# A change to a kernel

A Trainium2 kernel in Tile for eight cores. Each change is traced through the code before it is run; then its result is given, and at the end why.

## The inputs

From the reference program:

~~~python
D_MODEL = 1024
BATCH = 1
SEQ = 256
DEPTH = 2
GRID_W = 64
CTX_LEN = 256
F_GROUPS = 4
F_DIM = 64
F_WIDTH = F_GROUPS * F_DIM
A_HEADS = 4
A_DH = 64
A_DV = 2 * A_DH
A_QK_WIDTH = A_HEADS * 2 * A_DH
A_WIDTH = A_HEADS * A_DV
Q_BLOCK = 128
ROPE_BASE = 10000.0
G_GROUPS = 4
G_DIM = 64
G_WIDTH = G_GROUPS * G_DIM
CHUNK = 128
MIX_WIDTH = F_WIDTH + A_WIDTH + G_WIDTH
IN_COLS = F_WIDTH + 2 * A_QK_WIDTH + A_WIDTH + 2 * G_WIDTH
COL_SPLITS = [F_WIDTH, F_WIDTH + A_QK_WIDTH, F_WIDTH + 2 * A_QK_WIDTH, F_WIDTH + 2 * A_QK_WIDTH + A_WIDTH]
N_EXPERTS = 16
N_EXPERT_GROUPS = 4
EXPERTS_PER_GROUP = N_EXPERTS // N_EXPERT_GROUPS
TOP_K = 2
D_EXPERT = 512
LN_EPS = 1e-5
RMS_EPS = 1e-5
DEEPNORM_ALPHA = (2 * DEPTH) ** 0.25
DEEPNORM_BETA = (8 * DEPTH) ** -0.25
kernel_name = "hybrid_fourier_diffattn_sgu_moe_dit"
_drawn_inputs = setup_float32
def setup_float32(seed: int = 0) -> dict:
    key = jax.random.key(0)
    ks = jax.random.split(key, 22)
    D = D_MODEL
    f32 = jnp.float32
    def nrm(k, shape, scale):
        return jax.random.normal(k, shape, f32) * scale
    return {
        "x": nrm(ks[0], (BATCH, SEQ, D), 1.0),
        "c": nrm(ks[1], (BATCH, D), 1.0),
        "ctx": nrm(ks[2], (BATCH, CTX_LEN, D), 1.0),
        "c_ctx": nrm(ks[3], (D,), 1.0),
        "w_ada": nrm(ks[4], (DEPTH, D, 6 * D), 0.5 * D ** -0.5),
        "b_ada": nrm(ks[5], (DEPTH, 6 * D), 0.02),
        "w_in": nrm(ks[6], (DEPTH, D, IN_COLS), D ** -0.5),
        "w_fourier": nrm(ks[7], (DEPTH, F_GROUPS, F_DIM, F_DIM), F_DIM ** -0.5),
        "diff_lambda": nrm(ks[8], (DEPTH, 4, A_DH), 0.1),
        "diff_subln": 1.0 + nrm(ks[9], (DEPTH, A_DV), 0.02),
        "sgu_ln_g": 1.0 + nrm(ks[10], (DEPTH, G_WIDTH), 0.02),
        "sgu_ln_b": nrm(ks[11], (DEPTH, G_WIDTH), 0.02),
        "sgu_w": nrm(ks[12], (DEPTH, G_GROUPS, CHUNK, CHUNK), CHUNK ** -0.5),
        "sgu_b": 1.0 + nrm(ks[13], (DEPTH, G_GROUPS, CHUNK), 0.02),
        "w_out": nrm(ks[14], (DEPTH, MIX_WIDTH, D), DEEPNORM_BETA * MIX_WIDTH ** -0.5),
        "ln_g": 1.0 + nrm(ks[15], (DEPTH, 2, D), 0.02),
        "ln_b": nrm(ks[16], (DEPTH, 2, D), 0.02),
        "w_router": nrm(ks[17], (D, N_EXPERTS), D ** -0.5),
        "router_bias": nrm(ks[18], (N_EXPERTS,), 0.01),
        "moe_w1": nrm(ks[19], (DEPTH, N_EXPERTS, D, D_EXPERT), D ** -0.5),
        "moe_w3": nrm(ks[20], (DEPTH, N_EXPERTS, D, D_EXPERT), D ** -0.5),
        "moe_w2": nrm(ks[21], (DEPTH, N_EXPERTS, D_EXPERT, D), DEEPNORM_BETA * D_EXPERT ** -0.5),
    }
def setup_float32(seed=0):
    import zlib
    import numpy as np
    out = dict(_drawn_inputs(seed))
    spreads = {}
    factors = {'b_ada': 2.833,
     'diff_lambda': 8.0,
     'diff_subln': 25.701,
     'sgu_ln_g': 44.147,
     'sgu_ln_b': 36.405,
     'sgu_b': 38.259}
    for name, (base, spread) in spreads.items():
        noise = np.random.default_rng([zlib.crc32(name.encode()), seed]).standard_normal(out[name].shape)
        drawn = base * np.exp(spread * noise) if base else spread * noise
        out[name] = jnp.asarray(drawn.astype(out[name].dtype))
    for name, factor in factors.items():
        out[name] = (out[name] * factor).astype(out[name].dtype)
    return out
def setup_inputs():
    return {k: jnp.asarray(v).astype(jnp.bfloat16) for k, v in setup_float32(0).items()}
~~~

## The kernel

This version passes the check below. Parts that the changes do not touch are left out, as marked.

~~~python
import math
import numpy as np
import ml_dtypes
from concourse import mybir
import concourse.bass as bass
F32 = mybir.dt.float32
BF = mybir.dt.bfloat16
A = mybir.AluOpType
AF = mybir.ActivationFunctionType
X = mybir.AxisListType.X
GROUPS = [list(range(8))]
# ... lines 12 to 18 stand in the diff
        "w_ada": (None, None, SHARD),
        "b_ada": (None, SHARD),
# ... lines 21 to 24 left out
def _consts():
    bf = ml_dtypes.bfloat16
    ident = np.eye(128, dtype=np.float32)
# ... lines 28 to 51 left out
    cs = np.zeros((128, 2, 256), np.float32)
# ... lines 53 to 65 left out
    disp = np.zeros((128, 6, 128), np.float32)
    p = np.arange(128)
    for i, T in enumerate((64, 32)):
        same = (p[:, None] // T) == (p[None, :] // T)
# ... lines 70 to 73 left out
def kernel(tc, ins, outs):
    nc = tc.nc
    V, S, G, P = nc.vector, nc.scalar, nc.gpsimd, nc.tensor
# ... lines 77 to 81 left out
    pid = nc.partition_id()
# ... lines 83 to 86 left out
    cp = es.enter_context(tc.sbuf_pool(name="const", bufs=1))
# ... lines 88 to 90 left out
    sp = es.enter_context(tc.psum_pool(name="pss", bufs=1))
    tp = es.enter_context(tc.psum_pool(name="pst", bufs=2))
    def dma(out, in_, gate=None, q=None):
        d = (q or nc.sync).dma_start(out=out, in_=in_)
        if gate is not None:
            tc.add_manual_dep(d.ins, gate.ins.name,
# ... lines 97 to 99 left out
    def sdma(out, in_):
        return dma(out, in_, q=nc.scalar)
    def mm(out, lhsT, rhs, start, stop):
        return P.matmul(out, lhsT, rhs, start=start, stop=stop)
    def interleaved(items):
        o, w, r = items[0][:3]
        first = mm(o, w, r, True, False)
        with tc.issue_after(first.ins):
            for i, it in enumerate(items[1:]):
                mm(it[0], it[1], it[2], False, i == len(items) - 2)
    def bank(dt=F32):
        return pp.tile([128, 512], F32, name="bank")
    S.preload_act_table_set("natural_log_exp_and_others")
# ... lines 113 to 123 stand in the diff
        w = ins["w_ada"][l].rearrange("(a p) f -> p a f", p=128)
        for k in range(2):
            dma(t[:, k * 4:(k + 1) * 4], w[:, k * 4:(k + 1) * 4], gate)
        return t
    wada0 = ada_load(0)
    xr = ap.tile([128, 4, 1024], BF, name="xr", tag="b8", bufs=4)
    dma(xr[:, 0:2, :], ins["x"][0].rearrange("(c p) d -> p c d", p=128))
    dma(xr[:, 2:4, :], ins["ctx"][0].rearrange("(c p) d -> p c d", p=128))
    def win_load(l):
        t = wp.tile([128, 8, 832], BF, name="win")
        w = ins["w_in"][l].rearrange("(a p) f -> p a f", p=128)
        def keys(gate=None):
            dma(t[:, :, 192:320], w[:, :, bass.ds(768 + hh * 128, 128)], gate)
        def rest(gate=None):
            dma(t[:, :, 64:192], w[:, :, bass.ds(256 + hh * 128, 128)], gate)
            dma(t[:, :, 448:704], w[:, :, 2048:2304], gate)
            dma(t[:, :, 704:832], w[:, :, bass.ds(1792 + ss * 128, 128)], gate)
            dma(t[:, :, 320:448], w[:, :, bass.ds(1280 + hh * 128, 128)], gate)
            dma(t[:, :, 0:64], w[:, :, bass.ds(hh * 64, 64)], gate)
        return t, keys, rest
# ... lines 144 to 146 left out
    sdma(tab[:], tab_d[bass.ds(ss, 1), :, :].rearrange("o p f -> (o p) f"))
    cs = tab[:, 0:512].rearrange("p (k t) -> p k t", k=2)
    csq = tab[:, 512:768].rearrange("p (k t) -> p k t", k=2)
    def gdma(out, in_):
# ... lines 151 to 160 stand in the diff
        dma(ta[:], w[256:768, :].rearrange("(a p) f -> p a f", p=128), gate)
        ts = wp.tile([128, 2, 1024], BF, name="wos")
        dma(ts[:], w[768:1024, :].rearrange("(a p) f -> p a f", p=128), gate)
        tf = wp.tile([64, 4, 1024], BF, name="wof")
        dma(tf[:], w[0:256, :].rearrange("(a p) f -> p a f", p=64), gate)
        return ta, ts, tf
    def w1_load(l, e, gate):
        t = wp.tile([128, 8, 512], BF, name=f"w1_{e}")
        dma(t[:], ins["moe_w1"][l, e].rearrange("(a p) f -> p a f", p=128), gate)
        return t
    def w3_load(l, e, gate):
        t = wp.tile([128, 8, 512], BF, name=f"w3_{e}")
        dma(t[:], ins["moe_w3"][l, e].rearrange("(a p) f -> p a f", p=128), gate)
        return t
    def w2_load(l, e, gate):
        t = wp.tile([128, 4, 1024], BF, name=f"w2_{e}")
        dma(t[:], ins["moe_w2"][l, e].rearrange("(a p) f -> p a f", p=128), gate)
        return t
# ... lines 179 to 186 stand in the diff
    S.activation(cth[:], tps[:, 0:16], AF.Exp, scale=-1.0)
    V.tensor_scalar(cth[:], cth[:], 1.0, None, A.add)
# ... lines 189 to 205 stand in the diff
        interleaved([(ps[:, i * 2:i * 2 + 2], wada[:, k, i * 128:(i + 1) * 128], cact[:, :, k], k == 7)
                     for kh in range(2) for i in range(6) for k in range(kh * 4, kh * 4 + 4)])
        ms = ap.tile([128, 6, 2], F32, name=f"ms{l}")
        gate_ms[0] = V.tensor_tensor(ms[:], ps[:, 0:12].rearrange("p (i s) -> p i s", s=2),
# ... lines 210 to 222 left out
    dft = cp.tile([128, 2, 2, 128], BF, name="dft")
    dlr = cp.tile([128, 2, 4, 64], BF, name="dlr")
    wrb = cp.tile([128, 8, 16], BF, name="wrb")
    rbb = cp.tile([128, 16], BF, name="rbb")
# ... lines 227 to 232 stand in the diff
        late_dma(gln[:, :, 1, :], ins["sgu_ln_b"][:, bass.ds(ss * 128, 128)].unsqueeze(0).to_broadcast([128, 2, 128]))
        for gg in range(2):
            late_dma(bsb[gg * 64:(gg + 1) * 64, :, :],
# ... lines 236 to 260 stand in the diff
        s2 = ap.tile([128, 8, 2], F32, name=f"s2_{l}")
        V.tensor_scalar(s2[:], md[:, 4], 1.0, None, A.add)
        a2 = ap.tile([128, 8, 2], F32, name=f"a2_{l}")
        V.tensor_tensor(a2[:], s2[:], lng[:, l, 0, :].unsqueeze(2).to_broadcast([128, 8, 2]), A.mult)
        b2 = ap.tile([128, 8, 2], F32, name=f"b2_{l}")
        V.tensor_tensor(b2[:], s2[:], lnb[:, l, 0, :].unsqueeze(2).to_broadcast([128, 8, 2]), A.mult)
        V.tensor_tensor(b2[:], b2[:], md[:, 3], A.add)
        return s1, a2, b2
# ... lines 269 to 286 stand in the diff
    wrf = cp.tile([128, 8, 16], F32, name="wrf")
    rbf = cp.tile([128, 16], F32, name="rbf")
    def late_prep():
        dl2 = cp.tile([128, 2, 2, 64], F32, name="dl2")
        dlv = dlr[:].rearrange("p l (a b) d -> p l a b d", a=2)
        for l in range(2):
            V.tensor_tensor(dl2[:, l], dlv[:, l, :, 0, :], dlv[:, l, :, 1, :], A.mult)
        dls = cp.tile([128, 4], F32, name="dls")
        V.tensor_reduce(dls[:], dl2[:].rearrange("p l a d -> p (l a) d"), X, A.add)
        S.activation(dls[:], dls[:], AF.Exp)
        for l in range(2):
            li = 0.8 - 0.6 * math.exp(-0.3 * l)
            V.scalar_tensor_tensor(nlam[:, l:l + 1], dls[:, 2 * l + 1:2 * l + 2], -li, dls[:, 2 * l:2 * l + 1],
                                   A.add, A.subtract)
        G.tensor_copy(wrf[:], wrb[:])
        G.tensor_copy(rbf[:], rbb[:])
    def prep_l(l):
        ps = bank()
# ... lines 305 to 311 stand in the diff
    def a2a(dst, src):
        with tc.collective(replica_groups=GROUPS, shared_outs=[dst], sems=1) as c:
# ... lines 314 to 375 stand in the diff
                eb = ap.tile([128, 2, 512], BF, name=f"e{st}", tag=f"at{st}")
                ls = ap.tile([128, 2], F32, name=f"ls{st}")
                es = []
                for c in range(2):
                    sps = sp.tile([128, 512], F32, name="sps", bufs=2)
# ... lines 381 to 400 stand in the diff
            zps = zb = None
            for st, (nk, k0, ls, es) in enumerate(pieces):
                V.reciprocal(ls[:], ls[:])
# ... lines 404 to 413 left out
                if st == 0:
# ... lines 415 to 417 left out
                    for ci in range(2 * ns):
                        mm(zps[:, ci * 128:(ci + 1) * 128], fT[:, ci * 128:(ci + 1) * 128], ccw[:, l, :], True, True)
                    zb = ap.tile([128, 4, 128], BF, name="zb")
                    S.copy(zb[:, 0:2 * ns, :].rearrange("p a b -> p (a b)"), zps[:, 0:nf])
# ... lines 422 to 430 stand in the diff
                    mm(ops[:, st * 128:(st + 1) * 128], vb[:, o0 + kt, :], aT[:, kt, :], kt == 0, kt == n - 1)
            sq = ap.tile([128, 256], BF, name="osq")
            S.activation(sq[:, 0:nq], ops[:, 0:nq], AF.Square)
# ... lines 434 to 448 left out
            V.tensor_tensor(vnb[:], vn[:], gln[:, l, 1, :], A.add)
            mps = sp.tile([128, 512], F32, name="sps", bufs=2)
# ... lines 451 to 456 stand in the diff
            for st in range(ns):
                V.scalar_tensor_tensor(snd_a[:, :, st * 16:(st + 1) * 16],
                                       ops[:, st * 128:(st + 1) * 128].rearrange("p (r j) -> p r j", j=16),
# ... lines 460 to 472 left out
        return rcv_s, rcv_a
    def bcm(t, T):
# ... lines 475 to 481 stand in the diff
            S.activation(zz[:, hs, 1, :], z[:, hs], AF.Square)
            S.copy(zz[:, hs, 0, :], z[:, hs])
        ps = bank()
        for dt in range(8):
            mm(ps[:, 0:2 * T], on1024, zz[:, dt, :, :].rearrange("p a t -> p (a t)"), dt == 0, dt == 7)
        sq = ap.tile([128, T], F32, name="lsq", tag="lsq")
# ... lines 488 to 502 stand in the diff
        z = ap.tile([128, 8, T], F32, name="z", tag="qz")
        for hf in range(2):
            hs = slice(hf * 4, hf * 4 + 4)
            zh = z[:, hs].rearrange("p a (s t) -> p a s t", s=ns)
            res_gate[0] = V.tensor_tensor(zh, mmps[:, hs].rearrange("p a (s t) -> p a s t", s=ns),
                                          g[:, hs, 0:ns].unsqueeze(3).to_broadcast([128, 4, ns, n]), A.mult)
# ... lines 509 to 515 stand in the diff
        ps = bank()
        o = ps[:, 0:8 * T].rearrange("p (a t) -> p a t", a=8)
        rcv_s, rcv_a = rcv
# ... lines 519 to 526 left out
        for m in range(8):
            mc = slice(m * 128, (m + 1) * 128)
            for g in range(4):
                items.append((o[:, m, :], wof[:, g, mc],
                              rcv_s[0:64, 2 * g:2 * g + 2, 16:16 + fa].rearrange("p c (s j) -> p s c j", j=16)))
            for q in range(2):
# ... lines 533 to 556 stand in the diff
        with tc.collective(replica_groups=GROUPS, shared_outs=[htok[:]], sems=1) as c:
# ... lines 558 to 566 stand in the diff
        V.reciprocal(sc[:], sc[:])
        sel = ap.tile([128, 16], F32, name="sel")
        V.tensor_tensor(sel[:], sc[:], rbf[:], A.add)
# ... lines 570 to 576 left out
        gs = ap.tile([128, 4], F32, name="gs")
        gs2 = ap.tile([128, 4], F32, name="gs2")
        V.tensor_tensor(gs[:], hv_[:, :, 0], hv_[:, :, 1], A.add)
        V.tensor_tensor(gs2[:], mv_[:, :, 0], mv_[:, :, 1], A.max)
# ... lines 581 to 588 stand in the diff
        V.max(t8[:], sel[:])
        mk = ap.tile([128, 16], BF, name="mk")
        V.tensor_scalar(mk[:], sel[:], t8[:, 1:2], None, A.is_ge)
        nmk = ap.tile([128, 16], F32, name="nmk")
        V.tensor_scalar(nmk[:], sel[:], t8[:, 1:2], 10000.0, A.is_lt, A.mult)
# ... lines 594 to 600 stand in the diff
        V.reciprocal(gm[:], gm[:])
        gsd = ap.tile([128, 8, 6], F32, name=f"gsd{l}", tag="gsd")
        V.tensor_scalar(gsd[:, :, 0:2], gsel[:].rearrange("p (d e) -> p d e", e=2), gm[:, 0:1], None, A.mult)
        V.tensor_tensor(gsd[:, :, 2:4], nmk[:].rearrange("p (d e) -> p d e", e=2),
# ... lines 605 to 612 stand in the diff
        per = 8 // nb
        iota = disp[:, 4:6, :].rearrange("p a b -> p (a b)")
        cap = 192 if ns == 2 else 128
        V.tensor_tensor(pads[0][:, 8:16, :], gr[:, 1:9, 4:6], gr[:, 0:8, 4:6], A.add)
        V.tensor_tensor(pads[1][:, 8:16, :], pads[0][:, 8:16, :], pads[0][:, 6:14, :], A.add)
        V.tensor_tensor(pads[2][:, 8:16, :], pads[1][:, 8:16, :], pads[1][:, 4:12, :], A.add)
        pos = ap.tile([128, 8, 2], F32, name="pos")
# ... lines 620 to 625 stand in the diff
            tail = C > 128
            nch = 3 if tail else 2
            if base:
                pk_ = ap.tile([128, 8, 2], F32, name="posk")
                V.tensor_scalar(pk_[:], pos[:], float(-base), None, A.add)
            else:
                pk_ = pos
# ... lines 633 to 643 stand in the diff
            i = 0
            for kk in range(per):
                pb = [bank() for _ in range(nb)]
# ... lines 647 to 653 left out
            at = ap.tile([128, 2, 4, C], BF, name="at", tag="at1")
# ... lines 655 to 660 left out
            def slots():
                gsp = sp.tile([128, 512], F32, name="sps", bufs=2)
                for c, ps_, e, sl in chunks:
                    for r in range(8):
# ... lines 665 to 671 stand in the diff
                                P.transpose(tps[ps_, r * T:(r + 1) * T], oh[0:T, r, e, sl], ident[0:T, 0:T],
                                            tile_position=(0, ps_.start))
                    S.copy(st_[:, c, :], tps[:, 0:N])
            for e in range(2):
                w1, w3, w2 = wts[e]
                for hm in range(2):
# ... lines 678 to 684 left out
                    th = ap.tile([128, 2 * C], F32, name="th", tag="th", bufs=2)
# ... lines 686 to 689 left out
                    V.tensor_tensor(th[:], th[:], p1[:, 0:2 * C], A.mult)
                    V.tensor_tensor(at[:, e, 2 * hm:2 * hm + 2, :].rearrange("p m s -> p (m s)"), th[:],
                                    p3[:, 0:2 * C], A.mult)
# ... lines 693 to 700 stand in the diff
                for d2 in range(2):
                    yp = bank()
# ... lines 703 to 712 left out
            for m in range(8):
# ... lines 714 to 718 left out
                if base:
                    V.tensor_tensor(dst, src, dst, A.add)
                elif m % 2:
                    V.tensor_copy(dst, src)
# ... lines 723 to 733 stand in the diff
        ps = bank()
        for hf in range(2):
# ... lines 736 to 738 left out
    grs = []
# ... lines 740 to 743 left out
    pads = []
# ... lines 745 to 750 left out
    for st in range(2):
        V.tensor_copy(qs[:, :, st, :], hT5[:, :, st, bass.ds(ss, 1), :].rearrange("p a o t -> p a (o t)"))
    gsx = ap.tile([128, 8, 128], BF, name="gsx", tag="zz")
    V.tensor_copy(gsx[:], hT[:, :, bass.ds(hh * 128, 128)])
    rcv = stage_a(0, win0, lambda dt, c0, n: hT[:, dt, c0 * 128:(c0 + n) * 128],
                  lambda dt: qs[:, dt, :, :].rearrange("p s t -> p (s t)"),
# ... lines 757 to 774 stand in the diff
        s1_1, a2_1, b2_1 = derive(1, md1)
        an = ap.tile([128, 8, 2], F32, name="an")
        bn = ap.tile([128, 8, 2], F32, name="bn")
        V.tensor_tensor(an[:], s1_1[:], lng[:, 0, 1, :].unsqueeze(2).to_broadcast([128, 8, 2]), A.mult)
# ... lines 779 to 801 stand in the diff
    c1 = hh % 2
# ... lines 803 to 809 stand in the diff
            return hag5[:, c0, dt, :, :]
# ... lines 811 to 828 stand in the diff
    fin = ap.tile([128, 8, 256], BF, name="fin", tag="b8", bufs=4)
# ... lines 830 to 836 left out
~~~

## The check

Each version is built for the chip and then run in the instruction-level simulator with its race detector on. The run must end, and the outputs must be finite and agree with the reference within bounds. A version can fail by a data race, a semaphore race, a deadlock, NaN or inf, wrong values, a read of memory that it has not written, or a refusal by the build. The simulator fills memory that was never written with NaN and refuses most reads of bytes that still belong to an earlier tile. Tile gives a tile its slot at its first write; tiles of one tag take their slots in the order in which the code first writes them, while other ready work may be reordered; a deadlock over slots is found when the kernel is built.

## Change 1, to the kernel above

~~~diff
--- before.py
+++ after.py
@@ -12,7 +12,6 @@
 ALPHA = 4.0 ** 0.25
 LN_EPS = 1e-5
 RMS_EPS = 1e-5
-OVERFLOW = False
 SHARD = ("core_a", "core_b", "hbm")
 def input_shard_spec():
     return {
@@ -113,11 +112,12 @@
     epsc = cp.tile([128, 1], F32, name="epsc")
     V.memset(epsc[:], LN_EPS)
     pk = cp.tile([128, 768], BF, name="pk")
-    crow = cp.tile([16, 128], BF, name="crow")
-    rows = cp.tile([80, 128], BF, name="rows")
+    crow = cp.tile([28, 128], BF, name="crow")
+    rows = cp.tile([66, 128], BF, name="rows")
     dma(crow[0:8, :], ins["c"][0, :].rearrange("(a p) -> a p", p=128))
     sdma(crow[8:16, :], ins["c_ctx"][:].rearrange("(a p) -> a p", p=128))
     sdma(pk[:], pack_d[:, :])
+    sdma(crow[16:28, :], ins["b_ada"][:, :].rearrange("l (a p) -> (l a) p", p=128))
     ident, rotT, on1024, on128, ones, cc = [pk[:, i * 128:(i + 1) * 128] for i in range(6)]
     def ada_load(l, gate=None):
         t = wp.tile([128, 8, 768], BF, name="wada")
@@ -151,10 +151,13 @@
         return dma(out, in_, q=nc.gpsimd)
     def late_dma(out, in_):
         return dma(out, in_, gate_ms[0])
-    gdma(rows[0:12, :], ins["b_ada"][:, :].rearrange("l (a p) -> (l a) p", p=128))
-    gdma(rows[12:44, :], ins["ln_g"][:, :, :].rearrange("l k (a p) -> (l k a) p", p=128))
-    gdma(rows[44:76, :], ins["ln_b"][:, :, :].rearrange("l k (a p) -> (l k a) p", p=128))
-    gdma(rows[76:78, :], ins["diff_subln"][:, :])
+    gdma(rows[0:32, :], ins["ln_g"][:, :, :].rearrange("l k (a p) -> (l k a) p", p=128))
+    gdma(rows[32:64, :], ins["ln_b"][:, :, :].rearrange("l k (a p) -> (l k a) p", p=128))
+    gdma(rows[64:66, :], ins["diff_subln"][:, :])
+    xor_ = cp.tile([64, 1024], BF, name="xor_")
+    for st, nm_ in enumerate(("x", "ctx")):
+        for c in range(2):
+            gdma(xor_[st * 32 + c * 16:st * 32 + (c + 1) * 16, :], ins[nm_][0, bass.ds(pid * 16 + c * 128, 16), :])
     def wout_load(l, gate):
         w = ins["w_out"][l]
         ta = wp.tile([128, 4, 1024], BF, name="woa")
@@ -179,8 +182,9 @@
     def rsqrt(out, in_, eps):
         S.activation(out, in_, AF.Ln, bias=eps)
         S.activation(out, out, AF.Exp, scale=-0.5)
-    tps = tp.tile([128, 512], BF, name="tps")
-    P.transpose(tps[:, 0:16], crow[:, :], ident[0:16, 0:16])
+    tps = tp.tile([128, 1024], BF, name="tps")
+    P.transpose(tps[:, 0:28], crow[:, :], ident[0:28, 0:28])
+    badaT = cp.tile([128, 12], F32, name="badaT")
     cT = cp.tile([128, 16], F32, name="cT")
     V.tensor_copy(cT[:], tps[:, 0:16])
     cth = cp.tile([128, 16], F32, name="cth")
@@ -189,17 +193,25 @@
     V.reciprocal(cth[:], cth[:])
     cact = cp.tile([128, 2, 8], BF, name="cact")
     V.tensor_tensor(cact[:].rearrange("p a b -> p (a b)"), cth[:], cT[:], A.mult)
-    tps = tp.tile([128, 512], BF, name="tps")
-    P.transpose(tps[:, 0:78], rows[0:78, :], ident[0:78, 0:78])
-    prm = cp.tile([128, 80], F32, name="prm")
-    V.tensor_copy(prm[:, 0:78], tps[:, 0:78])
-    bada = prm[:, 0:12].rearrange("p (l a) -> p l a", l=2)
-    lng = prm[:, 12:44].rearrange("p (l k a) -> p l k a", l=2, k=2)
-    lnb = prm[:, 44:76].rearrange("p (l k a) -> p l k a", l=2, k=2)
+    V.tensor_copy(badaT[:], tps[:, 16:28])
+    bada = badaT[:].rearrange("p (l a) -> p l a", l=2)
+    prm = cp.tile([128, 66], F32, name="prm")
+    lng = prm[:, 0:32].rearrange("p (l k a) -> p l k a", l=2, k=2)
+    lnb = prm[:, 32:64].rearrange("p (l k a) -> p l k a", l=2, k=2)
     subl = cp.tile([128, 2], F32, name="subl")
-    for l in range(2):
-        li = 0.8 - 0.6 * math.exp(-0.3 * l)
-        V.tensor_scalar(subl[:, l:l + 1], prm[:, 76 + l:77 + l], 1.0 - li, None, A.mult)
+    xown = ap.tile([128, 8, 64], F32, name="xown")
+    def params():
+        tps = tp.tile([128, 1024], BF, name="tps")
+        P.transpose(tps[:, 0:66], rows[0:66, :], ident[0:66, 0:66])
+        V.tensor_copy(prm[:], tps[:, 0:66])
+        for l in range(2):
+            li = 0.8 - 0.6 * math.exp(-0.3 * l)
+            V.tensor_scalar(subl[:, l:l + 1], prm[:, 64 + l:65 + l], 1.0 - li, None, A.mult)
+    def own_tokens():
+        tps = tp.tile([128, 1024], BF, name="tps")
+        for dt in range(8):
+            P.transpose(tps[:, dt * 64:(dt + 1) * 64], xor_[:, dt * 128:(dt + 1) * 128], ident[0:64, 0:64])
+        S.copy(xown[:].rearrange("p a t -> p (a t)"), tps[:, 0:512])
     gate_ms = [None]
     def mods(l, wada):
         ps = bank()
@@ -227,6 +239,8 @@
     disp = cp.tile([128, 6, 128], BF, name="disp")
     def late_loads():
         win0_rest(gate_ms[0])
+        late_dma(dlr[:].rearrange("p l k d -> p (l k d)"),
+             ins["diff_lambda"][:, :, :].rearrange("l k d -> (l k d)").unsqueeze(0).to_broadcast([128, 512]))
         for l in range(2):
             late_dma(wsr[:, l], ins["sgu_w"][l, bass.ds(ss * 2, 2), :, :].rearrange("g q p -> q g p"))
         late_dma(gln[:, :, 0, :], ins["sgu_ln_g"][:, bass.ds(ss * 128, 128)].unsqueeze(0).to_broadcast([128, 2, 128]))
@@ -236,25 +250,10 @@
                  ins["sgu_b"][:, bass.ds(ss * 2 + gg, 1), :].rearrange("l o q -> o l q").to_broadcast([64, 2, 128]))
         late_dma(wf[:], ins["w_fourier"][:, bass.ds(hh, 1), :, :].rearrange("l o c d -> (o c) l d"))
         late_dma(dft[:].rearrange("p k t n -> p (k t n)"), dft_d[bass.ds(ss, 1), :, :].rearrange("o p f -> (o p) f"))
-        late_dma(dlr[:].rearrange("p l k d -> p (l k d)"),
-             ins["diff_lambda"][:, :, :].rearrange("l k d -> (l k d)").unsqueeze(0).to_broadcast([128, 512]))
         late_dma(wrb[:], ins["w_router"][:, :].rearrange("(a p) e -> p a e", p=128))
         late_dma(rbb[:], ins["router_bias"][:].unsqueeze(0).to_broadcast([128, 16]))
         late_dma(disp[:].rearrange("p a b -> p (a b)"), disp_d[:, :])
     md0 = mods(0, wada0)
-    xT = ap.tile([128, 8, 512], BF, name="xT", tag="b8", bufs=4)
-    for dt in range(8):
-        tps = tp.tile([128, 512], BF, name="tps")
-        for sc in range(4):
-            P.transpose(tps[:, sc * 128:(sc + 1) * 128], xr[:, sc, dt * 128:(dt + 1) * 128], ident)
-        if dt % 2:
-            V.tensor_copy(xT[:, dt, :], tps[:])
-        else:
-            S.copy(xT[:, dt, :], tps[:])
-    xown = ap.tile([128, 8, 64], F32, name="xown")
-    G.tensor_copy(
-        xown[:].rearrange("p a (s j) -> p a s j", s=4),
-        xT[:].rearrange("p a (s t) -> p a s t", s=4)[:, :, :, bass.ds(pid * 16, 16)])
     def derive(l, md):
         s1 = ap.tile([128, 8, 2], F32, name=f"s1_{l}")
         V.tensor_scalar(s1[:], md[:, 1], 1.0, None, A.add)
@@ -269,18 +268,25 @@
     s1_0 = ap.tile([128, 8, 2], F32, name="s1x")
     gate_m = V.tensor_scalar(s1_0[:], md0[:, 1], 1.0, None, A.add)
     wout0 = wout_load(0, gate_m)
-    w1a, w3a = w1_load(0, 0, gate_m), w3_load(0, 0, gate_m)
+    wada1 = ada_load(1, gate_m)
     sh0 = md0[:, 0]
     hT = ap.tile([128, 8, 512], BF, name="hT", tag="b8", bufs=4)
-    for dt in range(8):
+    for dp in range(4):
+        tps = tp.tile([128, 1024], BF, name="tps")
         for st in range(2):
-            o, i = hT[:, dt, st * 256:(st + 1) * 256], xT[:, dt, st * 256:(st + 1) * 256]
-            if st == 1 and dt % 2 == 0:
-                S.activation(o, i, AF.Identity, bias=sh0[:, dt, st:st + 1], scale=s1_0[:, dt, st:st + 1])
-            else:
-                (G if dt in (5, 7) and st == 1 else V).tensor_scalar(
-                    o, i, s1_0[:, dt, st:st + 1], sh0[:, dt, st:st + 1], A.mult, A.add)
-    _, a2_0, b2_0 = derive(0, md0)
+            for d2 in range(2):
+                for c in range(2):
+                    P.transpose(tps[:, d2 * 512 + st * 256 + c * 128:d2 * 512 + st * 256 + (c + 1) * 128],
+                                xr[:, st * 2 + c, (dp * 2 + d2) * 128:(dp * 2 + d2 + 1) * 128], ident)
+        for d2 in range(2):
+            dt = dp * 2 + d2
+            for st in range(2):
+                o = hT[:, dt, st * 256:(st + 1) * 256]
+                i = tps[:, d2 * 512 + st * 256:d2 * 512 + (st + 1) * 256]
+                if st == 1:
+                    S.activation(o, i, AF.Identity, bias=sh0[:, dt, st:st + 1], scale=s1_0[:, dt, st:st + 1])
+                else:
+                    hlast = V.tensor_scalar(o, i, s1_0[:, dt, st:st + 1], sh0[:, dt, st:st + 1], A.mult, A.add)
     nlam = cp.tile([128, 2], F32, name="nlam")
     ccw = cp.tile([64, 2, 128], BF, name="ccw")
     wsT = cp.tile([128, 2, 2, 128], BF, name="wsT")
@@ -305,7 +311,7 @@
         for k in range(2):
             mm(ps[0:64, k * 64:(k + 1) * 64], cc[0:64, k * 64:(k + 1) * 64], wf[:, l, :], True, True)
         S.copy(ccw[:, l, :], ps[0:64, 0:128])
-        tps = tp.tile([128, 512], BF, name="tps")
+        tps = tp.tile([128, 1024], BF, name="tps")
         for gg in range(2):
             P.transpose(tps[:, gg * 128:(gg + 1) * 128], wsr[:, l, gg, :], ident)
         S.copy(wsT[:, l].rearrange("p g q -> p (g q)"), tps[:, 0:256])
@@ -314,62 +320,48 @@
             inc = c.remote_dma_broadcast_einops(dst, src, remote_sem=c.sems[0],
                                                 rearrange="R p S f -> S p R f")
             c.wait_inc(c.sems[0], inc, acquire=[dst])
+    def warm(rhs, n):
+        wps = sp.tile([128, 512], F32, name="sps", bufs=2)
+        for _ in range(n):
+            mm(wps[:, 0:rhs.shape[-1]], ident, rhs, True, True)
     def stage_a(l, win, hv, qsel, gsel, ns):
         fa = 16 * ns
         snd_a = ap.tile([128, 8, fa], BF, name=f"snda{l}", tag="snda")
         snd_s = ap.tile([128, 8, 16 + fa], BF, name=f"snds{l}", tag="snds")
         G.memset(snd_s[64:128, :, 16:16 + fa], 0.0)
         nq = 128 * ns
-        kps = bank()
-        for dt in range(8):
-            kmm = mm(kps[:], win[:, dt, 192:320], hv(dt, 0, 4), dt == 0, dt == 7)
-        kT = ap.tile([128, 512], BF, name="kT")
-        S.copy(kT[:], kps[:])
-        qps = bank()
-        for dt in range(8):
-            mm(qps[:, 0:nq], win[:, dt, 64:192], qsel(dt), dt == 0, dt == 7)
-        qT = ap.tile([128, 256], BF, name="qT")
-        qcp = S.activation(qT[:, 0:nq], qps[:, 0:nq], AF.Copy, scale=0.125)
-        gps = bank()
-        for dt in range(8):
-            mm(gps[:, 0:256], gsel(dt), win[:, dt, 448:704], dt == 0, dt == 7)
-        for dt in range(8):
-            mm(gps[:, 256:384], win[:, dt, 704:832], gsel(dt), dt == 0, dt == 7)
-        rps = bank()
-        mm(rps[:, 0:256], rotT, kT[:, 0:256], True, True)
-        mm(rps[:, 256:384], rotT, qT[:, 0:128], True, True)
-        t1 = ap.tile([128, 384], F32, name="rt1", tag="th", bufs=2)
-        t2 = ap.tile([128, 384], F32, name="rt2", tag="th", bufs=2)
-        V.tensor_tensor(t1[:, 0:256], kps[:, 0:256], cs[:, 0, :], A.mult)
-        V.tensor_tensor(t1[:, 256:384], qps[:, 0:128], csq[:, 0, :], A.mult)
-        V.tensor_tensor(t2[:, 0:256], rps[:, 0:256], cs[:, 1, :], A.mult)
-        V.tensor_tensor(t2[:, 256:384], rps[:, 256:384], csq[:, 1, :], A.mult)
-        V.tensor_tensor(kT[:, 0:256], t1[:, 0:256], t2[:, 0:256], A.add)
-        qadd = V.tensor_tensor(qT[:, 0:128], t1[:, 256:384], t2[:, 256:384], A.add)
-        vps = bank()
-        vb = ap.tile([128, 4, 128], BF, name="vb")
-        if l == 0:
-            for ci in range(4):
-                for dt in range(8):
-                    vmm = mm(vps[:, ci * 128:(ci + 1) * 128], hv(dt, ci, 1), win[:, dt, 320:448], dt == 0, dt == 7)
-            S.copy(vb[:].rearrange("p a b -> p (a b)"), vps[:])
-        else:
+        with tc.manual_schedule(engines={mybir.EngineType.PE}):
+            kps = bank()
             for dt in range(8):
-                mm(vps[:], win[:, dt, 320:448], hv(dt, 0, 4), dt == 0, dt == 7)
-            vT = ap.tile([128, 512], BF, name="vT")
-            S.copy(vT[:], vps[:])
-            tps = tp.tile([128, 512], BF, name="tps")
-            for ci in range(4):
-                P.transpose(tps[:, ci * 128:(ci + 1) * 128], vT[:, ci * 128:(ci + 1) * 128], ident)
-            V.tensor_copy(vb[:].rearrange("p a b -> p (a b)"), tps[:])
-        if l == 0:
-            with tc.issue_after(vmm.ins), tc.issue_after(qadd.ins), tc.issue_after(qcp.ins):
-                late_prep()
-                prep_l(0)
-        fps = bank()
-        nf = 256 * ns
-        with tc.manual_schedule(engines={mybir.EngineType.PE}):
+                mm(kps[:], win[:, dt, 192:320], hv(dt, 0, 4), dt == 0, dt == 7)
+            kT = ap.tile([128, 512], BF, name="kT")
+            S.copy(kT[:], kps[:])
+            qps = bank()
+            for dt in range(8):
+                mm(qps[:, 0:nq], win[:, dt, 64:192], qsel(dt), dt == 0, dt == 7)
+            qT = ap.tile([128, 256], BF, name="qT")
+            S.activation(qT[:, 0:nq], qps[:, 0:nq], AF.Copy, scale=0.125)
+            rps = sp.tile([128, 512], F32, name="sps", bufs=2)
+            rpq = sp.tile([128, 512], F32, name="sps", bufs=2)
+            mm(rps[:, 0:256], rotT, kT[:, 0:256], True, True)
+            gps = bank()
+            for dt in range(8):
+                mm(gps[:, 0:256], gsel(dt), win[:, dt, 448:704], dt == 0, dt == 7)
+            mm(rpq[:, 0:128], rotT, qT[:, 0:128], True, True)
+            for dt in range(8):
+                mm(gps[:, 256:384], win[:, dt, 704:832], gsel(dt), dt == 0, dt == 7)
+            t1 = ap.tile([128, 384], F32, name="rt1", tag="th", bufs=2)
+            t2 = ap.tile([128, 384], F32, name="rt2", tag="th", bufs=2)
+            V.tensor_tensor(t1[:, 0:256], kps[:, 0:256], cs[:, 0, :], A.mult)
+            V.tensor_tensor(t2[:, 0:256], rps[:, 0:256], cs[:, 1, :], A.mult)
+            V.tensor_tensor(kT[:, 0:256], t1[:, 0:256], t2[:, 0:256], A.add)
+            V.tensor_tensor(t1[:, 256:384], qps[:, 0:128], csq[:, 0, :], A.mult)
+            V.tensor_tensor(t2[:, 256:384], rpq[:, 0:128], csq[:, 1, :], A.mult)
+            V.tensor_tensor(qT[:, 0:128], t1[:, 256:384], t2[:, 256:384], A.add)
+            fps = bank()
+            nf = 256 * ns
             pieces = []
+            vb = ap.tile([128, 4, 128], BF, name="vb")
             for st in range(ns):
                 nk = 512 if st == 0 else 256
                 k0 = 0 if st == 0 else 256
@@ -381,20 +373,46 @@
                     mm(sps[:, 0:nk], qT[c * 64:(c + 1) * 64, st * 128:(st + 1) * 128],
                        kT[c * 64:(c + 1) * 64, k0:k0 + nk], True, True)
                     nm = ap.tile([128, 1], F32, name=f"nm{st}{c}")
-                    V.tensor_reduce(nm[:], sps[:, 0:nk], X, A.max, negate=True)
+                    red = V.tensor_reduce(nm[:], sps[:, 0:nk], X, A.max, negate=True)
                     e = eb[:, c, :]
-                    S.activation(e[:, 0:nk], sps[:, 0:nk], AF.Exp, bias=nm[:], accum_out=ls[:, c:c + 1])
+                    eact = S.activation(e[:, 0:nk], sps[:, 0:nk], AF.Exp, bias=nm[:], accum_out=ls[:, c:c + 1])
                     es.append(e)
                 pieces.append((nk, k0, ls, es))
                 if st == 0:
-                    for dt in range(8):
-                        mm(fps[0:64, 0:nf], win[:, dt, 0:64], hv(dt, 0, 2 * ns), dt == 0, dt == 7)
+                    vps = bank()
+                    if l == 0:
+                        for ci in range(4):
+                            for dt in range(8):
+                                mm(vps[:, ci * 128:(ci + 1) * 128], hv(dt, ci, 1), win[:, dt, 320:448],
+                                   dt == 0, dt == 7)
+                        S.copy(vb[:].rearrange("p a b -> p (a b)"), vps[:])
+                        with tc.issue_after(red.ins), tc.issue_after(eact.ins):
+                            late_prep()
+                    else:
+                        for dt in range(8):
+                            mm(vps[:], win[:, dt, 320:448], hv(dt, 0, 4), dt == 0, dt == 7)
+                        vT = ap.tile([128, 512], BF, name="vT")
+                        S.copy(vT[:], vps[:])
+            for dt in range(8):
+                mm(fps[0:64, 0:nf], win[:, dt, 0:64], hv(dt, 0, 2 * ns), dt == 0, dt == 7)
+            if l == 0:
+                with tc.issue_after(red.ins), tc.issue_after(eact.ins):
+                    prep_l(0)
+                    params()
+            else:
+                tps = tp.tile([128, 1024], BF, name="tps")
+                for ci in range(4):
+                    P.transpose(tps[:, ci * 128:(ci + 1) * 128], vT[:, ci * 128:(ci + 1) * 128], ident)
+                V.tensor_copy(vb[:].rearrange("p a b -> p (a b)"), tps[:, 0:512])
             g2 = ap.tile([128, 384], F32, name="g2", tag="hf")
             S.activation(g2[:], gps[:, 0:384], AF.Square)
             V.tensor_scalar(g2[:], g2[:], 0.044715, 1.0, A.mult, A.add)
             V.tensor_tensor(g2[:], g2[:], gps[:, 0:384], A.mult)
             S.activation(g2[:], g2[:], AF.Exp, scale=-1.5957691216057308)
             V.tensor_scalar(g2[:], g2[:], 1.0, 1e30, A.add, A.min)
+            S.activation(g2[:], g2[:], AF.Ln)
+            S.activation(g2[:], g2[:], AF.Exp, scale=-1.0)
+            V.tensor_tensor(g2[:], g2[:], gps[:, 0:384], A.mult)
             fT = ap.tile([64, 512], BF, name="fT")
             S.copy(fT[:, 0:nf], fps[0:64, 0:nf])
             aTs = []
@@ -422,9 +440,6 @@
                 else:
                     V.tensor_copy(aT[:, 0:2, :].rearrange("p a b -> p (a b)"), aps[:, 0:256])
                 aTs.append((aT, nk // 128, k0 // 128))
-            S.activation(g2[:], g2[:], AF.Ln)
-            S.activation(g2[:], g2[:], AF.Exp, scale=-1.0)
-            V.tensor_tensor(g2[:], g2[:], gps[:, 0:384], A.mult)
             ops = bank()
             for st, (aT, n, o0) in enumerate(aTs):
                 for kt in range(n):
@@ -451,6 +466,9 @@
             mm(mps[:, 0:nq], on128, sq[:, 0:nq], True, True)
             rst = ap.tile([128, 256], F32, name="orst")
             rsqrt(rst[:, 0:nq], mps[:, 0:nq], epsc[:, 0:1])
+            if l == 0:
+                own_tokens()
+            warm(aTs[0][0][:].rearrange("p a b -> p (a b)"), 6)
             xps = sp.tile([128, 512], F32, name="sps", bufs=2)
             for gg in range(2):
                 mm(xps[gg * 64:(gg + 1) * 64, 0:128], vnb[:, gg * 64:(gg + 1) * 64], wsT[:, l, gg, :], True, True)
@@ -475,7 +493,7 @@
         return t.unsqueeze(1).to_broadcast([128, 8, T])
     def bct(t, T):
         return t.unsqueeze(2).to_broadcast([128, 8, T])
-    def layernorm(z, T, nm):
+    def layernorm(z, T, ns, a, b, out, out_v=None):
         zz = ap.tile([128, 8, 2, T], BF, name="zz", tag="zz")
         for hf in range(2):
             hs = slice(hf * 4, hf * 4 + 4)
@@ -488,15 +506,21 @@
         V.tensor_copy(sq[:], ps[:, 0:T])
         V.tensor_tensor(sq[:], sq[:], sq[:], A.mult)
         V.tensor_tensor(sq[:], ps[:, T:2 * T], sq[:], A.subtract)
-        rsqrt(sq[:], sq[:], epsc[:, 0:1])
-        V.tensor_tensor(z[:], z[:], bcm(ps[:, 0:T], T), A.subtract)
-        V.tensor_tensor(z[:], z[:], bcm(sq[:], T), A.mult)
-    def affine_st(out, xn, a, b, T, ns, eng, tmp):
         n = T // ns
         v = lambda t: t.rearrange("p a (s t) -> p a s t", s=ns)
         c = lambda t: t[:, :, 0:ns].unsqueeze(3).to_broadcast([128, 8, ns, n])
-        eng.tensor_tensor(v(tmp[:]), v(xn[:]), c(a), A.mult)
-        eng.tensor_tensor(v(out[:]), v(tmp[:]), c(b), A.add)
+        V.tensor_tensor(z[:], z[:], bcm(ps[:, 0:T], T), A.subtract)
+        rsqrt(sq[:], sq[:], epsc[:, 0:1])
+        tmp = ap.tile([128, 8, T], F32, name="tmpv", tag="tmpv")
+        V.tensor_tensor(v(tmp[:]), v(z[:]), c(a), A.mult)
+        V.tensor_tensor(tmp[:], tmp[:], bcm(sq[:], T), A.mult)
+        V.tensor_tensor(out, v(tmp[:]) if out_v is None else out_v(tmp), c(b) if out_v is None else b, A.add)
+        return sq
+    def carry(z, rstd, x, l, k, T):
+        tg = ap.tile([128, 8, T], F32, name="tmpg", tag="tmpg")
+        G.tensor_tensor(tg[:], z[:, :, 0:T], bcm(rstd[:, 0:T], T), A.mult)
+        G.tensor_tensor(tg[:], tg[:], bct(lng[:, l, k, :], T), A.mult)
+        G.tensor_tensor(x[:], tg[:], bct(lnb[:, l, k, :], T), A.add)
     res_gate = [None]
     def resid(mmps, g, xo, T, ns, nm):
         n = T // ns
@@ -509,7 +533,7 @@
             V.scalar_tensor_tensor(z[:, hs].rearrange("p a t -> p (a t)"), xo[:, hs].rearrange("p a t -> p (a t)"),
                                    ALPHA, z[:, hs].rearrange("p a t -> p (a t)"), A.mult, A.add)
         return z
-    def stage_b(l, rcv, wout, xo, md, a2, b2, ns, after_mix):
+    def stage_b(l, rcv, wout, xo, md, a2, b2, ns, after_mix, hook=None):
         woa, wos, wof = wout
         T = 32 * ns
         fa = 16 * ns
@@ -533,24 +557,24 @@
                 items.append((o[:, m, :], wos[:, q, mc], rcv_s[:, q:2 * (2 * ns):2, 0:16]))
         interleaved(items)
         z = resid(o, md[:, 2], xo, T, ns, "b")
-        layernorm(z, T, "b")
-        tmp = ap.tile([128, 8, T], F32, name="tmpv", tag="tmpv")
         hf = ap.tile([128, 8, T], F32, name="hf", tag="hf")
-        affine_st(hf, z, a2, b2, T, ns, V, tmp)
+        rstd = layernorm(z, T, ns, a2, b2, hf[:].rearrange("p a (s t) -> p a s t", s=ns))
+        if l == 0:
+            hook()
         nb = 128 // T
         per = 8 // nb
         W = per * 128
         hb = ap.tile([128, 8, T], BF, name=f"hb{l}", tag="hb")
         S.copy(hb[:, 0:4], hf[:, 0:4])
         S.copy(hb[:, 4:8], hf[:, 4:8])
+        tps = tp.tile([128, 1024], BF, name="tps")
+        for dt in range(8):
+            b, k = dt // per, dt % per
+            P.transpose(tps[b * T:(b + 1) * T, k * 128:(k + 1) * 128], hb[:, dt, :], ident, tile_position=(0, b * T))
         lps = bank()
         for dt in range(8):
             for b in range(nb):
                 mm(lps[b * T:(b + 1) * T, 0:16], hf[:, dt, :], wrf[:, dt, :], dt == 0, dt == 7)
-        tps = tp.tile([128, 512], BF, name="tps")
-        for dt in range(8):
-            b, k = dt // per, dt % per
-            P.transpose(tps[b * T:(b + 1) * T, k * 128:(k + 1) * 128], hb[:, dt, :], ident, tile_position=(0, b * T))
         hts = ap.tile([128, W], BF, name=f"hts{l}", tag="hts")
         S.copy(hts[:], tps[:, 0:W])
         htok = ap.tile([128, 8, W], BF, name=f"htok{l}", tag="b8", bufs=4)
@@ -558,9 +582,8 @@
             inc = c.remote_dma_broadcast_einops(htok[:], hts[:], remote_sem=c.sems[0], repeat="R p f -> S p R f")
             c.wait_inc(c.sems[0], inc, acquire=[htok[:]])
         x1 = ap.tile([128, 8, T], F32, name=f"x1_{l}", tag="x1_")
-        tg = ap.tile([128, 8, T], F32, name="tmpg", tag="tmpg")
-        G.tensor_tensor(tg[:], z[:], bct(lng[:, l, 0, :], T), A.mult)
-        G.tensor_tensor(x1[:], tg[:], bct(lnb[:, l, 0, :], T), A.add)
+        def fin_x1():
+            carry(z, rstd, x1, l, 0, T)
         sc = ap.tile([128, 16], F32, name="sc")
         S.activation(sc[:], lps[:, 0:16], AF.Exp, scale=-1.0)
         V.tensor_scalar(sc[:], sc[:], 1.0, None, A.add)
@@ -581,8 +604,7 @@
         V.tensor_tensor(gs[:], gs[:], gs2[:], A.max)
         gm = ap.tile([128, 1], F32, name="gm")
         V.tensor_reduce(gm[:], gs[:], X, A.max)
-        V.tensor_scalar(gs[:], gs[:], gm[:, 0:1], 1.0, A.is_ge, A.subtract)
-        V.tensor_scalar(gs[:], gs[:], 1e30, None, A.mult)
+        V.tensor_scalar(gs[:], gs[:], gm[:, 0:1], -1e30, A.is_lt, A.mult)
         V.tensor_tensor(sel[:].rearrange("t (g b) -> t g b", b=4), sel[:].rearrange("t (g b) -> t g b", b=4),
                         gs[:].unsqueeze(2).to_broadcast([128, 4, 4]), A.add)
         t8 = ap.tile([128, 8], F32, name="t8")
@@ -594,7 +616,9 @@
         pps = bank()
         ci = 2 * (2 - ns)
         mm(pps[:, 0:16], disp[:, ci, :], mk[:], True, True)
-        mm(pps[:, 16:32], disp[:, ci + 1, :], mk[:], True, True)
+        lastp = mm(pps[:, 16:32], disp[:, ci + 1, :], mk[:], True, True)
+        with tc.issue_after(lastp.ins):
+            warm(hts[:], 9 if l == 0 else 14)
         gsel = ap.tile([128, 16], F32, name="gsel")
         V.tensor_tensor(gsel[:], mk[:], sc[:], A.mult)
         V.tensor_reduce(gm[:], gsel[:], X, A.add)
@@ -605,8 +629,8 @@
                         pps[:, 0:16].rearrange("p (d e) -> p d e", e=2), A.add)
         V.tensor_copy(gsd[:, :, 4:6], pps[:, 16:32].rearrange("p (d e) -> p d e", e=2))
         a2a(grs[l][:, 1:9, :], gsd[:])
-        return htok, x1, grs[l]
-    def stage_c(l, htok, gr, wts, ns, mid=None):
+        return htok, x1, grs[l], fin_x1
+    def stage_c(l, htok, gr, wts, ns, fin_x1):
         T = 32 * ns
         N = 8 * T
         nb = 128 // T
@@ -620,6 +644,9 @@
         V.tensor_tensor(pos[:], gr[:, 1:9, 2:4], pads[2][:, 7:15, :], A.add)
         cmx = ap.tile([128, 1], F32, name="cmx")
         cnt = ap.tile([128, 1], mybir.dt.int32, name="cnt")
+        V.tensor_reduce(cmx[:], pads[2][:, 15, :], X, A.max)
+        V.tensor_copy(cnt[:], cmx[:])
+        n_slots = nc.values_load(cnt[0:1, 0:1], min_val=0, max_val=512)
         ghl = ap.tile([128, 8, 2, 2], BF, name="ghl")
         ysn = ap.tile([128, 2, 8, 4 * T], BF, name=f"ysn{l}", tag="b8", bufs=4)
         def one_pass(base, C):
@@ -633,11 +660,13 @@
             oh = ap.tile([128, 8, 2, C], BF, name="oh", tag="qz")
             for r in range(8):
                 for e in range(2):
-                    eng = G if (r % 4 == 3 and e == 1) else V
-                    eng.tensor_scalar(oh[:, r, e, :], iota[:, 0:C], pk_[:, r, e:e + 1], None, A.is_equal)
+                    onp = r % 4 == 3 and e == 1
+                    ohi = (G if onp else V).tensor_scalar(oh[:, r, e, :], iota[:, 0:C], pk_[:, r, e:e + 1], None,
+                                                          A.is_equal)
+                    lastg = ohi if onp else (lastg if r or e else None)
             if not base:
-                V.tensor_reduce(cmx[:], pads[2][:, 15, :], X, A.max)
-                V.tensor_copy(cnt[:], cmx[:])
+                with tc.issue_after(lastg.ins):
+                    fin_x1()
                 V.tensor_copy(ghl[:, :, :, 0], gr[:, 1:9, 0:2])
                 V.tensor_tensor(ghl[:, :, :, 1], gr[:, 1:9, 0:2], ghl[:, :, :, 0], A.subtract)
             hs = ap.tile([128, 8, 2 * C], BF, name="hs", tag="hs")
@@ -665,7 +694,7 @@
                         mm(gsp[ps_, 2 * c:2 * c + 2], oh[0:T, r, e, sl], ghl[0:T, r, e, :], r == 0, r == 7)
                 V.tensor_reduce(gsl[:], gsp[:, 0:2 * nch].rearrange("p (e h) -> p e h", h=2), X, A.add)
                 for c in range(nch):
-                    tps = tp.tile([128, 512], BF, name="tps")
+                    tps = tp.tile([128, 1024], BF, name="tps")
                     for c2, ps_, e, sl in chunks:
                         if c2 == c:
                             for r in range(8):
@@ -693,8 +722,6 @@
                 if not base and e == 0:
                     with tc.issue_after(pmm.ins):
                         slots()
-                        if mid is not None:
-                            mid()
             if base:
                 slots()
             for c in range(nch):
@@ -723,11 +750,9 @@
                 else:
                     S.copy(dst, src)
         one_pass(0, cap)
-        if OVERFLOW:
-            n = nc.values_load(cnt[0:1, 0:1], min_val=0, max_val=512)
-            with tc.If(n > cap):
-                for base in range(cap, N, 128):
-                    one_pass(base, 128)
+        with tc.If(n_slots > cap):
+            for base in range(cap, N, 128):
+                one_pass(base, 128)
         yrc = ap.tile([128, 2, 8, 4 * T], BF, name=f"yrc{l}", tag="b8", bufs=4)
         for hf in range(2):
             a2a(yrc[:, hf], ysn[:, hf])
@@ -757,18 +782,8 @@
                   lambda dt: gsx[:, dt, :], 2)
     nxt = {}
     def after_mix0(g):
-        nxt["w1"], nxt["w3"] = w1_load(0, 1, g), w3_load(0, 1, g)
-        nxt["w2"] = w2_load(0, 0, g)
+        nxt["w"] = [[w1_load(0, e, g), w3_load(0, e, g)] for e in range(2)]
         prep_l(1)
-    hall, x1, grc = stage_b(0, rcv, wout0, xown, md0, a2_0, b2_0, 2, after_mix0)
-    gg0 = cp.tile([128, 1], F32, name="gg0")
-    gate_g = V.tensor_copy(gg0[:], grc[:, 1, 0:1])
-    moe0 = [[w1a, w3a, nxt["w2"]], [nxt["w1"], nxt["w3"], w2_load(0, 1, gate_g)]]
-    wada1 = ada_load(1, gate_g)
-    win1, kk, rr = win_load(1)
-    kk(gate_g)
-    rr(gate_g)
-    wout1 = wout_load(1, gate_g)
     mid = {}
     def mid0():
         md1 = mods(1, wada1)
@@ -779,23 +794,28 @@
         V.tensor_tensor(bn[:], s1_1[:], lnb[:, 0, 1, :].unsqueeze(2).to_broadcast([128, 8, 2]), A.mult)
         V.tensor_tensor(bn[:], bn[:], md1[:, 0], A.add)
         mid.update(md1=md1, a2=a2_1, b2=b2_1, an=an, bn=bn)
-    ys = stage_c(0, hall, grc, moe0, 2, mid0)
+    _, a2_0, b2_0 = derive(0, md0)
+    htok, x1, grc, fin_x1 = stage_b(0, rcv, wout0, xown, md0, a2_0, b2_0, 2, after_mix0, mid0)
+    gg0 = cp.tile([128, 1], F32, name="gg0")
+    gate_g = V.tensor_copy(gg0[:], grc[:, 1, 0:1])
+    moe0 = [nxt["w"][e] + [w2_load(0, e, gate_g)] for e in range(2)]
+    win1, kk, rr = win_load(1)
+    kk(gate_g)
+    rr(gate_g)
+    wout1 = wout_load(1, gate_g)
+    moe1 = [[w1_load(1, e, gate_g), w3_load(1, e, gate_g)] for e in range(2)]
+    ys = stage_c(0, htok, grc, moe0, 2, fin_x1)
     md1, a2_1, b2_1, an, bn = [mid[k] for k in ("md1", "a2", "b2", "an", "bn")]
     z = resid(ys, md0[:, 5], x1, 64, 2, "c")
-    w1n = [w1_load(1, e, res_gate[0]) for e in range(2)]
-    layernorm(z, 64, "c")
     hb = ap.tile([128, 8, 64], BF, name="hbn", tag="hb")
-    tmp = ap.tile([128, 8, 64], F32, name="tmpv", tag="tmpv")
-    affine_st(hb, z, an, bn, 64, 2, V, tmp)
+    rstd = layernorm(z, 64, 2, an, bn, hb[:].rearrange("p a (s t) -> p a s t", s=2))
+    warm(hb[:].rearrange("p a t -> p (a t)"), 6)
     hag = ap.tile([128, 8, 512], BF, name="hag", tag="b8", bufs=4)
     with tc.collective(replica_groups=GROUPS, shared_outs=[hag[:]], sems=1) as c:
         inc = c.remote_dma_broadcast_einops(hag[:], hb[:].rearrange("p a t -> p (a t)"),
                                             remote_sem=c.sems[0], repeat="R p f -> S p R f")
         c.wait_inc(c.sems[0], inc, acquire=[hag[:]])
     x2 = ap.tile([128, 8, 32], F32, name="x2")
-    tg = ap.tile([128, 8, 32], F32, name="tg32", tag="tmpg")
-    G.tensor_tensor(tg[:], z[:, :, 0:32], bct(lng[:, 0, 1, :], 32), A.mult)
-    G.tensor_tensor(x2[:], tg[:], bct(lnb[:, 0, 1, :], 32), A.add)
     hag5 = hag[:].rearrange("p r (a s j) -> p s a r j", a=8, s=4)
     qs1 = ap.tile([128, 8, 8, 16], BF, name="qs1", tag="qz")
     gs1 = ap.tile([128, 8, 8, 16], BF, name="gs1", tag="zz")
@@ -803,7 +823,9 @@
     hag4 = hag[:].rearrange("p r (a s) -> p r a s", a=8)
     hag_a = hag[:].rearrange("p r (a s) -> p a r s", a=8)
     g1 = V.tensor_copy(qs1[:], hag_a[:, :, :, bass.ds(ss * 16, 16)])
-    moe1 = [[w1n[e], w3_load(1, e, g1), w2_load(1, e, g1)] for e in range(2)]
+    for e in range(2):
+        moe1[e].append(w2_load(1, e, g1))
+    carry(z, rstd, x2, 0, 1, 32)
     V.tensor_copy(gs1[:], hag_a[:, :, :, bass.ds(c1 * 16, 16)])
     def hv1(dt, c0, n):
         if n == 1:
@@ -811,18 +833,15 @@
         return hag5[:, c0:c0 + n, dt, :, :]
     rcv = stage_a(1, win1, hv1, lambda dt: qs1[:, dt, :, :].rearrange("p r j -> p (r j)"),
                   lambda dt: gs1[:, dt, :, :].rearrange("p r j -> p (r j)"), 1)
-    hall, x1, grc = stage_b(1, rcv, wout1, x2, md1, a2_1, b2_1, 1, lambda g: None)
-    ys = stage_c(1, hall, grc, moe1, 1)
+    htok, x1, grc, fin_x1 = stage_b(1, rcv, wout1, x2, md1, a2_1, b2_1, 1, lambda g: None)
+    ys = stage_c(1, htok, grc, moe1, 1, fin_x1)
     z = resid(ys, md1[:, 5], x1, 32, 1, "d")
-    layernorm(z, 32, "d")
-    t32 = ap.tile([128, 8, 32], F32, name="t32", tag="tmpv")
-    V.tensor_tensor(t32[:], z[:], bct(lng[:, 1, 1, :], 32), A.mult)
     xo = ap.tile([128, 2, 32, 4], BF, name="xo")
-    V.tensor_tensor(xo[:].rearrange("p h t q -> p q h t"), t32[:].rearrange("p (q h) t -> p q h t", h=2),
-                    lnb[:, 1, 1, :].rearrange("p (q h) -> p q h", h=2).unsqueeze(3).to_broadcast([128, 4, 2, 32]),
-                    A.add)
+    layernorm(z, 32, 1, lng[:, 1, 1, :].unsqueeze(2),
+              lnb[:, 1, 1, :].rearrange("p (q h) -> p q h", h=2).unsqueeze(3).to_broadcast([128, 4, 2, 32]),
+              xo[:].rearrange("p h t q -> p q h t"), lambda t: t[:].rearrange("p (q h) t -> p q h t", h=2))
     fo = ap.tile([128, 256], BF, name="fo")
-    tps = tp.tile([128, 512], BF, name="tps")
+    tps = tp.tile([128, 1024], BF, name="tps")
     for d in range(2):
         P.transpose(tps[:, d * 128:(d + 1) * 128], xo[:, d].rearrange("p t q -> p (t q)"), ident)
     V.tensor_copy(fo[:], tps[:, 0:256])
~~~

### Trace

1. Hunks in diff order.
- `OVERFLOW` goes. `crow` grows to 28 rows and takes `b_ada`; `rows` shrinks to 66 rows.
- `xor_` holds this core's 64 tokens, loaded by `gdma`. `tps` becomes [128, 1024] BF.
- `badaT`, `params()` and `own_tokens()` replace the eager `prm` block and the `xown` copy.
- The `dlr` load moves earlier. `xT` goes; `hT` is made straight from PSUM. `wada1` loads at `gate_m`.
- `warm` adds dummy matmuls in tag `sps`. `stage_a` is reordered under `manual_schedule` on PE.
- `layernorm` absorbs the affine and returns `sq`; `carry` is new.
- `stage_b` calls `hook`, transposes before the router, and returns `fin_x1`.
- `stage_c` loads `n_slots` early, calls `fin_x1` behind `lastg`, and now builds the `tc.If`.
- At top level, layer 1's w1 and w3 loads come before `stage_c(0)`, and the x2 `carry` comes after `g1`.

2. Parameter rows. `crow` rows 0:8, 8:16 and 16:28 are written by three DMAs, and 2·6·128 columns give 12 rows of `b_ada`. The transpose of 28 rows fills `tps[:, 0:28]`; `badaT` takes 16:28. `rows` takes 0:32, 32:64 and 64:66, and `subl` reads `prm[:, 64 + l:65 + l]`. The indices agree.
 `lng` is first used in `derive(0, md0)`, which now stands after `stage_a(0)`, and `params()` is called inside that `stage_a`. `V.tensor_copy(prm[:], ...)` is therefore written first.

3. Own tokens. Columns of `xor_` run stream·32 + c·16 + j, matching the four 128-token chunks of 16 per core. `own_tokens()` writes 8·64 = 512 bf16 columns of `tps` and `S.copy` moves them to `xown`, before `stage_b` reads it. The order (s, j) matches the removed copy.

4. `tps` width. 1024 bf16 is 2048 bytes, exactly one 2 KiB PSUM bank, so each slot still takes one bank. For `hT`, d2·512 + st·256 + c·128 ends at 1024. ScalarE and VectorE both read one tile, in one bank; the Trainium skill's PSUM page calls reads against reads on one bank and quadrant a collision. The Tile description states that same-bank accesses by two engines within a tensor are serialised, which closes this.

5. `stage_a` slots. `rps` and `rpq` take the two `sps` slots; the first score tile needs `rps`, last read by the `t2[:, 0:256]` product, which precedes the `kT` add that the score matmul needs anyway. The bank order is kps, qps, gps, vps, fps; kps and qps have been read by the rotary products before the scores. Can `late_prep` close a loop? It waits on `red` and `eact` of stream 0, and neither reads anything it makes. No loop appears there.

6. `warm`. For `aT` the width is 4·128 = 512; for `hts` it is W = 512, then 256. Each fits one [128, 512] F32 tile. Every matmul has start true, nothing reads the result, and the sources are written. It ends with its last matmul.

7. `layernorm`. (z − mean)·a·rstd + b equals the former sum. The removed in-place `V.tensor_tensor(z[:], z[:], bcm(sq[:], T), A.mult)` leaves z unscaled, and `carry` multiplies by `rstd` itself. The values agree, but `carry` now reads z later; its position matters next.

8. `fin_x1`, the lengthened life of z. In `resid`: `z = ap.tile([128, 8, T], F32, name="z", tag="qz")`. In `one_pass`: `oh = ap.tile([128, 8, 2, C], BF, name="oh", tag="qz")`. These share one tag and neither states `bufs`. Formerly the Pool read of z for `x1` stood in `stage_b` with no tie to `oh`.
 Now, after the `oh` loops: `with tc.issue_after(lastg.ins): fin_x1()`. Running the loop: at r=0, e=0 `onp` is false and `lastg` is None; at r=3, e=1 Pool writes and `lastg` is that; at r=7, e=1 Pool writes again, so `lastg` is the Pool write of `oh[:, 7, 1, :]`. The first op of `carry` is `G.tensor_tensor(tg[:], z[:, :, 0:T], ...)`, also on Pool, so it gets an edge behind that write.

9. Question: how many `qz` slots are there? The `ap` pool line is left out, so the default is bounded by space.
 - Weights: wada 12288, win 13312, woa 8192, wos 4096, wof 8192, six expert tiles 49152; together 95232 bytes per partition at one slot each.
 - `b8` is 32768 and `th` 3072, both with explicit `bufs`.
 - Printed `ap` tiles at the default: qz 6144 and hs 6144; zz, hf, tmpv and tmpg 8192; at0 and at1 5120; kT, qT, vb, vT, fT, zb, osq and orst 7168; hb and hts 2048; x1, xown and x2 5120; snda, snds, xo and fo 2304. Sum 42240.
 - Doubled this is 84480, and 84480 + 95232 + 35840 = 215552. The SBUF page of the Trainium skill gives about 208 KiB usable, 212992 bytes.
 - The constants still come on top, `xor_` 2048, `pk` 1536, `disp` 1536, `dft` 1024 and `dlr` 1024 among them, making 222720.
 Two slots by default do not fit, so the default is one, consistent with `bufs=2` being written out for `th`.

10. Following it with one slot. The first write of `oh` (r=0, e=0, VectorE) needs the slot of z. z is released only after all its readers, among them the Pool product in `carry`. That product is ordered behind `lastg`. `lastg` writes `oh`, which has no slot until z is released. The cycle is closed, and no other slot or reordering breaks it, since the edge is explicit. It occurs first in `stage_c(0)`.

11. Remaining places. Could `g1` and the x2 `carry` form the same loop? `qs1` also uses `qz`, but that `carry` has no edge to `g1`, so it can run first; no cycle. `moe1` loads reuse expert slots still read by `stage_c(0)`; their release does not need those loads, though the readers include the `tc.If` body, and how a load traced before it is placed after it is not shown. `n_slots` reads `cnt`, which is written just above it from `pads[2]`; that is in order.

12. Weighing. Values, indices and banks hold up. Step 10's cycle is certain on every schedule and lies in slot allocation, ahead of any run. The forecast is a deadlock over the `qz` slot, found when the kernel is built.

Verdict before the run: it deadlocks (chance of passing: 6 in 100).

### Result

The version deadlocked.

~~~text
concourse.bass_interp.DeadlockException: Deadlock detected!
Tile oh_942 (needed by I-950, InstTensorScalarPtr from kernel.py::664) is waiting for a slot of tag 'qz' of pool 'act' (bufs=1); all of that tag's slots are held by z_702.
Tile w1_0_909 (needed by I-910, InstDMACopy from kernel.py::93) is waiting for a slot of tag 'w1_0' (without tag= or offset=, a tile's tag is its name) of pool 'wts' (bufs=1); all of that tag's slots are held by w1_0_606.
Tile w3_0_911 (needed by I-912, InstDMACopy from kernel.py::93) is waiting for a slot of tag 'w3_0' (without tag= or offset=, a tile's tag is its name) of pool 'wts' (bufs=1); all of that tag's slots are held by w3_0_608.
Tile w1_1_913 (needed by I-914, InstDMACopy from kernel.py::93) is waiting for a slot of tag 'w1_1' (without tag= or offset=, a tile's tag is its name) of pool 'wts' (bufs=1); all of that tag's slots are held by w1_1_610.
Tile w3_1_915 (needed by I-916, InstDMACopy from kernel.py::93) is waiting for a slot of tag 'w3_1' (without tag= or offset=, a tile's tag is its name) of pool 'wts' (bufs=1); all of that tag's slots are held by w3_1_612.
If the tiles on a line above must be live at the same time, raise bufs= for their tag or give some of them another tag.
Core 0, ins I-960, InstTensorTensor from kernel.py::521 deadlocked waiting for instruction I-958, InstTensorScalarPtr from kernel.py::664 to start in instruction I-960
Core 0, ins I-961, InstTensorTensor from kernel.py::522 deadlocked waiting for instruction I-960, InstTensorTensor from kernel.py::521 to complete in instruction I-961
Core 0, ins I-961, InstTensorTensor from kernel.py::522 deadlocked waiting for instruction I-958, InstTensorScalarPtr from kernel.py::664 to start in instruction I-961
Core 0, ins I-962, InstTensorTensor from kernel.py::523 deadlocked waiting for instruction I-961, InstTensorTensor from kernel.py::522 to complete in instruction I-962
[cut]
~~~

## Trying a fix

Step 10 found this loop: oh_942 waits for the single qz slot of z_702, while carry's I-960 waits for Pool write I-958. Separate storage for z and oh preserves the intended Pool order. The w1 and w3 lines wait on stage_c(0), which is stuck; the message's tail is cut.

~~~diff
--- before.py
+++ after.py
@@ -525,5 +525,5 @@
     def resid(mmps, g, xo, T, ns, nm):
         n = T // ns
-        z = ap.tile([128, 8, T], F32, name="z", tag="qz")
+        z = ap.tile([128, 8, T], F32, name="z", tag="zres")
         for hf in range(2):
             hs = slice(hf * 4, hf * 4 + 4)
~~~

The first write of oh no longer needs the release of z, so lastg can start and carry can follow it. The new tag adds 8·64·4 = 2048 bytes per partition, against 6144 for a second qz slot; the single-slot estimate likely leaves room. Each later z follows the previous carry. The main risk is the early layer 1 expert loads, whose slots are released only after the readers in the tc.If body. Chance of passing: 60 in 100.

The patched version passed the check.

The run confirms that separate storage for `z` and `oh` ends the slot loop, and that the early expert loads and the built `tc.If` get through the check; the patched version was not run on a chip. The patch cures the fault. It gives up 2048 bytes per partition and keeps the order behind `lastg`. That the space would suffice rested on left-out lines until the build accepted it. No other place needs mending.

## Why change 1 failed

The rule that decides the case comes from the message and the Tile rules: a tile needs a free slot at its first write, and with one slot that means after the last use of the tile before it. Before the change the same tag pair was safe, because the Pool product that reads `z` was issued in `stage_b` with no edge to `oh`.

On a chip. The build stops while the instructions are being ordered, so no program exists and nothing reaches a chip.

The trace in hindsight. Step 10 decided it, on step 8's edge from `lastg` to the first operation of `carry`. The single slot in step 9 rested on the left-out pool line and was inferred from a space sum; the message confirms it.

Step 3 is false in "Columns of `xor_` run stream·32 + c·16 + j": those are rows (partitions), as `xor_[st * 32 + c * 16:...]` shows; its conclusion stands.

Step 10 takes the r=0, e=0 write as the blocked one. The message names I-950, likely r=3, e=1, the first Pool write. The cycle is the same.

Step 11 left open how the `moe1` loads are placed around the `tc.If`. The patched version keeps those loads and passed.

To carry over. When a change adds `issue_after` to a late reader of a tile, check whether the instruction it waits for writes, or depends on a write of, a later tile of the same tag. If no other slot of that tag can come free first, as with one slot, that closes a cycle, which is found when the kernel is built.
